# A change to a kernel

A Trainium2 kernel in raw Bass. Each change is traced through the code before it is run; then its result is given, and at the end why.

## The inputs

From the reference program:

~~~python
D_MODEL = 1024
BATCH = 1
SEQ = 256
DEPTH = 1
MIX_WIDTH = D_MODEL
HEAD_DIM = 64
SWA_Q_HEADS = 8
SWA_KV_HEADS = 2
SWA_GROUP = SWA_Q_HEADS // SWA_KV_HEADS
WINDOW = 128
BLOCK = 128
DIFF_HEADS = 4
DIFF_VDIM = 2 * HEAD_DIM
Q_BLOCK = 128
SWA_Q_COLS = SWA_Q_HEADS * HEAD_DIM
SWA_KV_COLS = SWA_KV_HEADS * HEAD_DIM
DIFF_QK_COLS = DIFF_HEADS * 2 * HEAD_DIM
DIFF_V_COLS = DIFF_HEADS * DIFF_VDIM
IN_COLS = SWA_Q_COLS + 2 * SWA_KV_COLS + 2 * DIFF_QK_COLS + DIFF_V_COLS
SWA_OUT = SWA_Q_HEADS * HEAD_DIM
DIFF_OUT = DIFF_HEADS * DIFF_VDIM
MEM_LEN = 256
CROSS_HEADS = 4
CROSS_HEAD_DIM = D_MODEL // CROSS_HEADS
D_FF = 4 * D_MODEL
ROPE_THETA = 10000.0
NORM_EPS = 1e-5
DEPTH_2 = 2
D_FF_2 = 2816
N_EVEN = (DEPTH_2 + 1) // 2
N_ODD = DEPTH_2 // 2
N_ADA = 9
EPS = 1e-6
NEG_INF = -1e30
CONV_WIDTH = 512
CONV_GROUPS = 8
CONV_TAPS = 3
MLA_HEADS = 8
MLA_NOPE = 64
MLA_ROPE = 32
MLA_V = 64
Q_LORA = 256
KV_LORA = 128
HY_IN = 3 * CONV_WIDTH + Q_LORA + KV_LORA + MLA_ROPE
def setup_inputs(seed=0):
    out = dict(first_inputs(seed))
    for name, value in second_inputs(seed + 1).items():
        if name != "x":
            out[name + "_2"] = value
    return out
def setup_inputs(seed=0):
    import zlib
    import numpy as np
    out = dict(_drawn_inputs(seed))
    spreads = {}
    factors = {'g_mix': 3.006,
     'sinks': 7.919,
     'lambda_q1': 3.711,
     'lambda_k2': 8.0,
     'g_diff': 4.324,
     'g_cross': 8.0,
     'g_mem': 8.0,
     'g_mlp': 3.185,
     'g_final': 2.747,
     'norm_g_2': 5.022,
     'final_g_2': 8.43,
     'hy_q_norm_2': 60.353,
     'hy_kv_norm_2': 64.0,
     'nsa_cmp_pe_2': 57.976,
     'nsa_gate_b_2': 64.0,
     'nsa_cmp_w1_2': 3.115}
    for name, (base, spread) in spreads.items():
        noise = np.random.default_rng([zlib.crc32(name.encode()), seed]).standard_normal(out[name].shape)
        drawn = base * np.exp(spread * noise) if base else spread * noise
        out[name] = __import__('jax').numpy.asarray(drawn.astype(out[name].dtype))
    for name, factor in factors.items():
        out[name] = (out[name] * factor).astype(out[name].dtype)
    return out
~~~

## The kernel

This version passes the check below. Parts that the changes do not touch are left out, as marked.

~~~python
import itertools
import math
from contextlib import ExitStack
import numpy as np
import concourse.bass as bass
from concourse import mybir
F32 = mybir.dt.float32
F32R = mybir.dt.float32r
I32 = mybir.dt.int32
ALU = mybir.AluOpType
ACT = mybir.ActivationFunctionType
AX = mybir.AxisListType
P = 128
S = 256
NT = S // P
D = 1024
# ... lines 17 to 22 left out
UNIT = 2048
RING = 3
WIDE = RING + 1
# ... lines 26 to 44 left out
        self.who = []
# ... lines 46 to 49 left out
        return sum(engine in w for w in self.who[:n + 1])
# ... lines 51 to 56 left out
class Plan:
    def __init__(self, A):
        self.A = A
        self.T, self.U = Turns(), Turns()
# ... lines 61 to 63 left out
        self.wide = False
# ... lines 65 to 68 left out
        self.groups = []
# ... lines 70 to 90 left out
        self.last_fill = None
# ... lines 92 to 96 left out
        self.keys_turned = []
# ... lines 98 to 100 left out
        self.slots.append(dict(n=WIDE if self.wide else RING, zc=self.zc_left))
# ... lines 102 to 105 left out
    def place_splits(self):
        last, zc = [None] * WIDE, None
        for u, s in enumerate(self.slots):
# ... lines 109 to 112 left out
            zc = s["zc"] or zc
# ... lines 114 to 123 left out
    def stage(self, kind, **kw):
        kw["kind"] = kind
        self.stages.append(kw)
        return kw
# ... lines 128 to 132 left out
        inner, self.stages = self.stages, outer
        return [("stage", st) for st in inner]
    def linear(self, w, K, N, dst, name, chunk0=0, side=None, tables=False, flush=None, lhs="a",
               blocks=None, inner=None, wide=None):
        kcs = K // P
        out, n_unit = [], 0
        head = self.edge_open is not None
# ... lines 140 to 143 left out
        for c0, w_, to in blocks:
# ... lines 145 to 148 left out
            for k0 in range(0, kcs, per):
                new, done = not whole or c0 == 0, k0 + per == kcs and (not whole or c0 + w_ == N)
                a0, a1 = (0, N) if whole else (c0, c0 + w_)
                if n_unit == wide:
                    self.wide = False
                if new:
                    u = self.unit(lambda j, k0=k0, a0=a0, a1=a1, per=per: wv[:, k0:k0 + per, a0:a1], per, a1 - a0)
                if head and not out and k0 == per:
                    post = self.edge_post(u)
                splits = self.tick(u - 1) if new and not (head and n_unit == 0) else []
                if k0 + per < kcs:
                    self.mark_w(u)
                else:
                    self.last_fill = fills[-1]
# ... lines 163 to 170 stand in the diff
                    ev.append(("tables", {}))
                if inner and n_unit in inner:
                    ev += self.nested(inner[n_unit])
                parts.append(dict(u=u, k0=k0, per=per, ev=ev, splits=splits, off=c0 - a0,
                                  width=a1 - a0, end=k0 + per == kcs))
                n_unit += 1
            out.append((c0, w_, parts, fills, to, post))
        return self.stage("linear", blocks=out, dst=dst, chunk0=chunk0, name=name, left=left, side=side, lhs=lhs)
    def out_begin(self, w, gate=None, k0=0):
        wv = w.rearrange("(k p) n -> p k n", p=P)
        last = self.groups[-1]["g"]
        return dict(w=wv, gate=gate, k0=k0, banks=[2 * ((last + 1 + nb) % 2) for nb in range(2)],
                    taken=[last - 1 + nb for nb in range(2)])
    def out_unit(self, o, k0, nb):
        return self.unit(lambda j: o["w"][:, k0:k0 + 4, 512 * nb:512 * nb + 512], 4, 512)
    def out_first(self, o, nb, tts=(0, 1)):
# ... lines 187 to 192 left out
    def out_rest(self, o):
        k0 = 4 - o["k0"]
# ... lines 195 to 199 left out
        ev = [self.ada_unit() for nb in range(2)]
# ... lines 201 to 205 left out
        return dict(acc0=acc0, low=low, host=host, banks=[[o["banks"][nb] + tt for nb in range(2)] for tt in range(NT)], gate=o["gate"])
    def edge(self, acc, scale=None, shift=None, eps=1e-6, mod=None, rescale=False, last=False):
        st = dict(acc=acc, scale=scale, shift=shift, eps=eps, mod=mod, last=last)
# ... lines 209 to 233 left out
        for who in "AD":
# ... lines 235 to 250 left out
        st, self.edge_open = self.edge_open, None
        st["turns"].append(self.rounds(2, ["D", "A"]))
        return dict(kind="edge_post", edge=st, splits=self.tick(b - 2, b + 1))
# ... lines 254 to 256 left out
        st = dict(n=n, src=src, width=width, scale=scale, shift=shift, chunk0=chunk0, eps=eps, to=to,
                  turn=len(self.T.who), need=self.last_fill)
        for who in "AD":
            self.n_squares[who] += 1
        self.n_rstd += 2
        st.update(squares=dict(self.n_squares), rstd=[self.n_rstd - 1, self.n_rstd])
# ... lines 263 to 265 left out
        for who in "AD":
# ... lines 267 to 269 left out
    def norm_turn(self, st, col0=0, width=None, **to):
        st = dict(st, col0=col0, width=width or st["width"], lo0=self.norm_rounds, hi0=self.n_hi, **to)
# ... lines 272 to 277 left out
        self.stage("norm_turn", **st)
        return st
    def norm_split(self, st):
        self.stage("norm_split", **st)
    def gate(self, layer, m):
        self.n_gates += 1
        self.ada_needed(layer, m)
        last = max(self.ada_done[layer, 2 * m + i] for i in range(2))
# ... lines 286 to 292 stand in the diff
        for c in range(c0, c0 + 4):
            self.left[c] = ("T", r[(c - c0) // 2])
        self.stage("o_T", chunk0=c0, rounds=r, ready=ready, n=n)
    def o_turn_tiles(self, c0, ready, n=None):
        r = self.rounds(2, "AD")
        for c in range(c0, c0 + 4):
            self.left[c] = ("tile", r)
        self.stage("o_T", chunk0=c0, rounds=r, ready=ready, n=n, tiles=True)
# ... lines 301 to 304 left out
    def ada_unit(self):
        out = []
        for m in list(self.ada_open):
            m["age"] += 1
            out += self.ada_step(m)
        latest = self.ada_open[-1] if self.ada_open else None
        if self.ada_todo and self.ada_room >= 6 and (latest is None or latest["age"] >= self.ada_every[self.ada_n % 2]):
            out += self.ada_start()
        self.ada_room -= 1
        return out
# ... lines 315 to 343 left out
    def mlp(self, kind, w_up, w_down, n, hb, gate, name):
# ... lines 345 to 347 left out
        ups, downs = (4, 4), ((2, 2) if kind == "relu2" else (2,))
# ... lines 349 to 418 left out
        return dict(acc0=acc0, low=low, host=host, banks=[[2 * tt + nb for nb in range(2)] for tt in range(NT)],
                    gate=gate and (self.n_gates, gate[2]))
# ... lines 421 to 463 left out
def make_plan(A):
# ... lines 465 to 471 left out
    def mem_stats():
        mem.append(p.norm_stats("mem", D, ("prm", G_MEM), eps=1e-5))
# ... lines 474 to 477 left out
    p.linear(A["w_in"][0], D, 2304, "z", "w_in", tables=True, inner={3: mem_stats, 4: mem_rows, 5: mem_first})
    after_in = p.last_fill
    p.norm_split(p.norm_turn(mem[0], 4, 512, to="a", chunk0=4))
# ... lines 481 to 490 stand in the diff
        diff(1)[1]()
        p.o_turn_tiles(4, "diff")
    def early(nb, *tts):
        return lambda: p.out_first(out[0], nb, tts or (0, 1))
    def diff(tt):
        return (lambda: p.stage("diff_sums", tt=tt, fill=p.groups[2 * tt + 1]["fill"]),
                lambda: p.stage("diff_scale", tt=tt))
    def last_fill():
        return p.groups[-1]["fill"]
    def first_end():
        p.o_turn_tiles(0, "U", last_fill())
        p.out_first(out[0], 1, (1,))
    def rest_then_early():
        p.o_turn(4, "U", last_fill())
        p.out_first(out[0], 1)
    attend("first", list(p.keys_turned), A["w_out"][0], None,
# ... lines 507 to 515 stand in the diff
    p.wide, p.zc_left = True, (p.groups[-1]["fill"], 0)
    p.edge(acc, ("prm", G_MLP), eps=1e-5)
    acc = p.mlp("relu2", A["w_up"][0], A["w_down"][0], N1, HB1, None, "mlp")
    for layer in range(2):
# ... lines 520 to 522 left out
        if layer == 0:
            latents = []
            def latent_stats():
                latents.append(p.norm_stats("cq", 256, ("prm", Q_NORM), to="h"))
                latents.append(p.norm_stats("ckv", 128, ("prm", KV_NORM), chunk0=2, to="h"))
            def latent_norms():
                turned = []
                for st in latents:
                    p.norm_rows(st)
                    turned.append(p.norm_turn(st))
                for st in turned:
                    p.norm_split(st)
            def ups():
                p.linear(A["hy_w_uq_2"][0], 256, 768, "z", "uq", lhs="h")
                p.linear(A["hy_w_ukv_2"][0], 128, 1024, "z768", "ukv", lhs="h", chunk0=2)
            def pack():
                p.stage("mla_pack", after=p.last_fill)
            turned = []
# ... lines 541 to 556 stand in the diff
            p.ada_until(69)
            acc = p.out_rest(out[0])
            p.wide, p.zc_left = True, (p.groups[-1]["fill"], 1)
        else:
            turned, r_cmp = [], []
            def keys():
                p.turned("k_nsa", 2, ["A", "A"])
                turned.extend(p.keys_turned)
            def rows():
                p.turned("w_nsa", 1, ["A"])
# ... lines 567 to 584 left out
            def cmp_out():
# ... lines 586 to 589 left out
            p.linear(A["nsa_w_in_2"][0], D, 1840, "z", "nsa_in", flush=5,
                     blocks=[(1024, 512, "z"), (1536, 304, "z"), (0, 512, "z"), (512, 512, "z")],
                     inner={2: keys, 3: rows, 5: hidden, 6: turn_hid, 7: cmp_out})
# ... lines 593 to 607 left out
def attention_groups(p, which):
    spec = []
    if which == "first":
        for t in range(NT):
            spec += [dict(kind="diff", t=t, h0=h, nh=4) for h in (0, 2)]
        for t in range(NT):
            spec += [dict(kind="swa", t=t, h0=h, nh=4) for h in (0, 4)]
    elif which == "cross":
        spec = [dict(kind="cross", t=t, h0=h, nh=2) for h in (0, 2) for t in range(NT)]
    elif which == "mla":
        spec = [dict(kind="mla", t=t, h0=h, nh=4) for t in range(NT) for h in (0, 4)]
    else:
        for br in (0, 1):
            spec += [dict(kind="nsa", br=br, t=t, h0=h, nh=4) for t in range(NT) for h in (0, 4, 8, 12)]
        spec += [dict(kind="cmp", t=t, h0=h, nh=8) for h in (0, 8) for t in range(NT)]
    first = len(p.groups)
    for i, g in enumerate(spec):
        g["g"] = first + i
        g["psum"] = g["kind"] in ("swa", "diff", "mla", "cross")
        p.n_taken += not g["psum"]
        g["taken"] = p.n_taken
        g["nk"] = S if g["kind"] == "cross" else (NC if g["kind"] == "cmp" else (g["t"] + 1) * P)
        nkc = 1 if g["kind"] == "cmp" else g["nk"] // P
        heads = {"diff": [0, 2], "cmp": [0, 1]}.get(g["kind"], list(range(g["nh"])))
        g["turn"] = [(h, kc) for h in heads for kc in range(nkc)]
        g["nkc"] = nkc
    p.groups += spec
    return spec
def attention_turns(p, spec, nest):
    inner = {}
    for i in range(len(spec) + 3):
        if 1 <= i <= len(spec):
            g = spec[i - 1]
            n = (len(g["turn"]) + 3) // 4
            g["rounds"] = [p.T.add("A") for k in range(n)]
            if g["kind"] in ("diff", "cmp"):
                p.mixed += 1
                g["mixed"] = p.mixed
        if 2 <= i < len(spec) + 2:
            spec[i - 2]["fill"] = p.U.add("D")
        if i in nest:
            inner[i] = [st for what, st in p.nested(nest[i])]
    return inner
def build(nc, A, out):
    p = make_plan(A)
    ctx = ExitStack()
    with ctx:
# ... lines 655 to 670 left out
        kz = sb("kz", [12, S])
# ... lines 672 to 674 left out
        gbc = sb("gbc", [D])
# ... lines 676 to 722 left out
        with nc.sbuf_tensor("zc", [P, NT, 2048], F32) as zc:
            pass
        wide = sb("wide", [2, UNIT], F32R)
# ... lines 726 to 730 left out
        ps = ctx.enter_context(nc.psum_tensor("ps", [P, 8, 512], F32))
# ... lines 732 to 743 left out
        t_ready, t_act, t_dve = sem("t_ready"), sem("t_act"), sem("t_dve")
# ... lines 745 to 766 left out
        cmp_r, cmp_rhi, cmp_rlo = sem("cmp_rows"), sem("cmp_rows_hi"), sem("cmp_rows_lo")
        gl_ready, gates_ready, stored = sem("gate_logits"), sem("gates_ready"), sem("stored")
        T, U = p.T, p.U
# ... lines 770 to 773 left out
        def wait_emptied(eng, turns, n, j=0):
            n_ = n(j if isinstance(j, int) else 2)
            for who, s in (("A", t_act if turns is T else u_act), ("D", t_dve if turns is T else u_dve)):
                if who in turns.who[n_]:
                    eng.wait_ge(s, at(j, lambda j: turns.emptied(who, n(j))))
# ... lines 779 to 805 left out
        def src_of(st):
            return {"mem": zc[:, :, 0:D], "cq": z[:, :, 1536:1792], "ckv": z[:, :, 1792:1920]}[st["src"]]
        def norm_dst(st):
# ... lines 809 to 817 stand in the diff
        def part(tt):
            return sp[:, tt, 512:1024]
        def flat(t):
# ... lines 821 to 836 left out
        def transposes(st):
            items, dst = [], []
            def pair(src, c0, to):
                items.append([(src[:, tt, c0 + k * P:c0 + (k + 1) * P], k * S + tt * P, P)
                              for k in range(2) for tt in range(NT)])
                if to is not None:
                    dst.append([(to, 0, P, 0, 512)])
            def shared_keys(c0, k0):
                items.append([(z[:, tt, c0:c0 + P], tt * P, P) for tt in range(NT)])
                dst.append([(kz[HD * (i % 2):HD * (i % 2) + HD, k0 + i:k0 + i + 1, :], HD * (i // 2), HD, 0, S)
                            for i in range(4)])
            kind = st["kind"]
            if kind == "qk1":
                for r in range(4):
                    pair(z, 256 * r + (0 if r < 2 else 256), qT[:, 2 * r:2 * r + 2, :])
                shared_keys(512, 0)
                for r in range(2):
                    pair(z, 1280 + 256 * r, None)
# ... lines 855 to 864 stand in the diff
                    items.append([(src[:, tt, (2 * r + k) * 96:(2 * r + k + 1) * 96], k * S + tt * P, P)
                                  for k in range(2) for tt in range(NT)])
                    dst.append([(to[0:96, 2 * r:2 * r + 2, :], 0, 96, 0, 512)])
            elif kind == "q_nsa":
                for r in range(2):
                    c0 = st["c0"] + 256 * r
                    pair(z, c0, qT[:, c0 // P:c0 // P + 2, :])
            elif kind == "k_nsa":
                pair(z, 1024, kz[:, 8:10, :])
# ... lines 874 to 903 left out
        def wait_hi(act, u):
# ... lines 905 to 907 left out
            if p.slots[u]["zc"]:
                fill, conv = p.slots[u]["zc"]
# ... lines 910 to 936 left out
        def _(sy):
            for tt in range(NT):
                sy.dma_start(x[:, tt], A["x"][0, tt * P:(tt + 1) * P, :]).then_inc(x_loaded[tt], 16)
            for u, (src, a, b, _) in enumerate(p.units):
                slot = u % RING
                if u == RING:
                    sy.dma_start(zc[:, :, 0:D], A["mem"][0].rearrange("(t p) d -> p t d", p=P)).then_inc(mem_loaded, 16)
# ... lines 944 to 962 left out
        def _(pe):
# ... lines 964 to 967 left out
            def turn(t, items, rows=P):
                wait_free(pe, T, lambda j: t)
# ... lines 970 to 986 left out
            def norm_turn(st):
# ... lines 988 to 995 left out
                early = range(min(2, len(st["rounds"])))
                for r in early:
                    wait_free(pe, T, lambda j: st["rounds"][r])
                    some(r, 0)
                pe.wait_ge(xn_dve, st["xn"]["D"])
                for r, t in enumerate(st["rounds"]):
                    if r not in early:
                        wait_free(pe, T, lambda j: t)
                        some(r, 0)
                    some(r, 1).then_inc(t_ready, 1)
            def edge_turns(st, tt):
                for q, (t, who, s) in enumerate(zip(st["turns"][tt], "DA", (xn_dve, xn_act))):
                    pe.wait_ge(s, st["xn"][who][tt])
# ... lines 1009 to 1016 left out
            def wait_left(st, k, tt):
# ... lines 1018 to 1022 left out
                elif kind == "tile":
                    wait_emptied(pe, T, lambda j: n[tt])
# ... lines 1025 to 1028 left out
                elif kind == "T":
                    wait_emptied(pe, T, lambda j: n)
                else:
                    pe.wait_ge(conv_done, n)
            def linear(st):
# ... lines 1034 to 1084 left out
            def ada_out(m):
                t = m["t"]
                pe.wait_ge(ada_sum, m["n"] + 1)
                wait_free(pe, T, lambda j: t)
# ... lines 1089 to 1093 left out
            def mlp(st):
                hb = st["hb"]
                def body(j):
                    for what, e, get in events(st, j):
# ... lines 1098 to 1123 left out
                        elif what == "down":
                            use(lambda j: e["u"])
                            wait_emptied(pe, T, lambda j: e["t"])
# ... lines 1127 to 1149 left out
            def turns_of(st):
# ... lines 1151 to 1160 left out
                else:
                    wait_emptied(pe, U, lambda j: st["after"])
# ... lines 1163 to 1166 left out
            def wait_taken(n):
                if p.groups[n]["psum"]:
                    pe.wait_ge(p_ready, n + 1)
                else:
                    pe.wait_ge(s_taken, p.groups[n]["taken"])
            def attend(st):
                gs = st["groups"]
                for t in st["turned"]:
                    wait_emptied(pe, T, lambda j: t)
                if st["which"] == "first":
# ... lines 1177 to 1183 stand in the diff
                    nk, t, h0, kind = g["nk"], g["t"], g["h0"], g["kind"]
                    q = slice(t * P, (t + 1) * P)
                    if kind == "cmp":
# ... lines 1187 to 1236 left out
                def values(g):
                    n, t, h0, kind, f = g["g"], g["t"], g["h0"], g["kind"], g["fill"]
                    for tr in g["rounds"]:
                        wait_emptied(pe, T, lambda j: tr)
# ... lines 1241 to 1248 left out
                    heads = [h for h, kc in g["turn"] if kc == 0]
                    for i, h in enumerate(heads):
                        if kind == "swa":
                            dv, v0, zt = HD, 640 + HD * (h0 // 4), z
                        elif kind == "diff":
                            dv, v0, zt = P, 1792 + P * (h0 + i), z
                        elif kind == "cross":
                            dv, v0, zt = S, D + S * (h0 + i), zc
                        elif kind == "mla":
                            dv, v0, zt = HD, 768 + P * (h0 + i) + HD, z
                        else:
                            dv, v0, zt = HD, D + 256 * (1 + g["br"]) + P + HD * (h0 // 8), z
                        for kc in range(g["nkc"]):
# ... lines 1262 to 1271 stand in the diff
                        turn_probs(gs[i - 1])
                    for inner in st["nest"].get(i, ()):
                        handle(inner)
# ... lines 1275 to 1285 left out
            def out_first(st):
# ... lines 1287 to 1291 left out
            def out_rest(st):
# ... lines 1293 to 1300 left out
            def cmp_hid(st):
                for kv, (u, t) in enumerate(zip(st["units"], st["rounds"])):
                    pe.wait_ge(cmp_rlo, kv + 1)
                    use(lambda j: u)
                    wait_free(pe, T, lambda j: t)
# ... lines 1306 to 1310 left out
            def cmp_turn(st):
                for kv, t in enumerate(st["rounds"]):
                    wait_emptied(pe, T, lambda j: st["hid"][kv])
                    turn(t, [(hid_rows[0:32, kv, :], 0, 32)])
            def cmp_out(st):
                for kv, t in enumerate(st["rounds"]):
                    wait_emptied(pe, T, lambda j: st["turned"][kv])
                    wait_free(pe, T, lambda j: t)
# ... lines 1319 to 1324 left out
                    last.then_inc(t_ready, 1)
            def gate(st):
                pe.wait_ge(t_dve, T.emptied("D", st["last"]))
# ... lines 1328 to 1334 stand in the diff
        def _(act):
            def rows(dst, r0, n, src):
                act.dma_start(dst[r0:r0 + n], src).then_inc(prm_loaded, 16)
# ... lines 1338 to 1378 left out
            def edge_columns(st, tt):
# ... lines 1380 to 1394 left out
                wait_emptied(act, T, lambda j: t0)
# ... lines 1396 to 1398 left out
                act.wait_ge(t_act, T.emptied("A", t1))
                edge_high(4, 4, tt)
            def edge(st):
                late, b = st.get("late", []), st.get("b")
# ... lines 1403 to 1425 left out
            def edge_post(st):
                late, b = st["edge"]["late"], st["edge"]["b"]
# ... lines 1428 to 1449 left out
            def norm_split(st):
                w = st["width"]
                for r, t in enumerate(st["rounds"]):
                    m = min(2, w // P - 2 * r)
                    wait_emptied(act, T, lambda j: t)
# ... lines 1455 to 1458 left out
            waiting = []
            def ada_ask(m=None):
                while waiting:
                    ada_load(waiting.pop(0))
                if m:
                    waiting.append(m)
            def ada_loaded_by(m):
                if any(w["n"] == m["n"] and w["h"] == m["q0"] // 4 for w in waiting):
                    ada_ask()
            def ada_load(m):
                if m["scores"]:
                    act.wait_ge(s_ready, m["scores"])
                    act.wait_ge(nlo_ready, m["norms"])
                if m["n"] and m["h"]:
                    act.wait_ge(ada_sum, m["n"])
                elif m["n"]:
                    act.wait_ge(ada_mid, (KC - 1) * (m["n"] - 1) + 5)
                h, c0 = m["h"], m["b"] * ADA_W
                wv = A["ada_w_2"][m["layer"]].rearrange("(k p) n -> p k n", p=P)
                act.dma_start(araw[h], wv[:, 4 * h:4 * h + 4, c0:c0 + ADA_W]).then_inc(ada_loaded[h], 16)
            def linear(st):
                for n0, w, parts, fills, to, post in st["blocks"]:
                    if post:
                        handle(post)
                    for part in parts:
                        if not (post and part["end"]):
                            split_hi(act, part["splits"])
                            ada_ask()
                        for tt in range(NT if part["end"] else 0):
                            if post and tt == 1:
                                split_hi(act, part["splits"])
                                ada_ask()
                            act.wait_ge(u_ready, fills[tt] + 1)
                            bank = ubank(fills[tt])[:, 0:w]
                            if to == "conv":
                                c = n0 // P + 2 * tt
                                dst, bank = zcf[:, c:c + 2, :], bank.rearrange("p (a b) -> p a b", b=S)
                            elif to == "zc":
                                dst = zc[:, tt, n0:n0 + w]
                            else:
                                off = n0 + (768 if to == "z768" else 0)
                                dst = z[:, tt, off:off + w]
                            act.activation(dst, bank, ACT.Copy).then_inc(u_act, 1)
                        for what, m in part["ev"]:
                            if what == "ada_in":
                                ada_ask(m)
                            elif what == "ada_q" and m["q0"] % 4 == 0:
                                ada_loaded_by(m)
                            elif what == "tables":
                                tables()
                            elif what == "stage":
                                handle(m)
# ... lines 1511 to 1548 left out
            def turns_of(st):
# ... lines 1550 to 1555 left out
            def o_T(st):
                if st["ready"] == "diff":
                    act.wait_ge(gdiff_ready, 1)
                for r, t in enumerate(st["rounds"]):
                    to, b = o_columns(st, r)
                    act.wait_ge(t_ready, t + 1)
                    act.activation(aT[to], tbank(t).rearrange("p (a b) -> p a b", b=b), ACT.Copy,
                                   scale=gdiff[:, 0:1] if st["ready"] == "diff" else 1.0).then_inc(t_act, 1)
            def exps(g):
                n, kind = g["g"], g["kind"]
                sb_ = n % 3
                act.wait_ge(m_ready, n + 1)
                if kind == "cmp":
                    v = probs(g)[:, 0:S].rearrange("p (h k) -> p h k", k=32)[:, :, 0:NC]
                    act.activation(v, v, ACT.Exp, scale=SWA_SCALE).then_inc(p_ready, 1)
                    return
                scale = {"cross": CROSS_SCALE, "mla": MLA_SCALE}.get(kind, SWA_SCALE)
                if kind == "swa":
                    act.activation(dsk[:, sb_, 1, :], dsk[:, sb_, 0, :], ACT.Exp)
                for h in range(g["nh"]):
                    v = probs(g)[:, h * S:h * S + g["nk"]]
                    src = sbank(n)[:, h * S:h * S + g["nk"]] if g["psum"] else v
                    ins = act.activation(v, src, ACT.Exp, bias=negm[:, sb_, h:h + 1], scale=scale,
                                         accum_out=sums[:, sb_, h:h + 1])
                ins.then_inc(p_ready, 1)
# ... lines 1581 to 1584 left out
                    act.activation(pT[:, g["g"] % 2, 4 * r:4 * r + m, :].rearrange("p a b -> p (a b)"),
                                   tbank(t)[:, 0:m * P], ACT.Copy).then_inc(t_act, 1)
# ... lines 1587 to 1594 stand in the diff
                        if i >= 3:
                            act.wait_ge(u_ready, gs[i - 3]["fill"] + 1)
                        probs_out(g)
                    for inner in st["nest"].get(i, ()):
                        handle(inner)
            def out_first(st):
                split_hi(act, st["splits"])
            def out_rest(st):
# ... lines 1603 to 1607 left out
            def conv(st):
                act.wait_ge(conv_y, 1)
                act.activation(aT[:, 0:4, :], zcf[:, 4:8, :], ACT.Copy).then_inc(conv_hi, 1)
            def cmp_rows(st):
                wait_emptied(act, T, lambda j: st["keys"])
# ... lines 1613 to 1620 left out
            def cmp_hid(st):
# ... lines 1622 to 1625 left out
            def gate(st):
                act.wait_ge(t_ready, st["t"] + 1)
                if st["n"] > 1:
                    act.wait_ge(gate_kept, 16 * (st["n"] - 1))
                act.activation(grow[0:8, :], tbank(st["t"])[0:8, 0:P], ACT.Copy).then_inc(t_act, 1)
# ... lines 1631 to 1637 stand in the diff
        @block.vector
        def _(dve):
            steps = [0]
# ... lines 1641 to 1671 left out
            def edge_gain_first(st, tt, nb):
                dve.wait_ge(gain_loaded, 16)
                dve.wait_ge(x_ready, st["added"][tt][nb])
                dve.tensor_tensor(gained(tt, nb), half(x, tt, nb), gbc[:, 512 * nb:512 * nb + 512], ALU.mult).then_inc(x_ready, 1)
# ... lines 1676 to 1720 left out
            def edge(st):
# ... lines 1722 to 1724 left out
                if st["mod"]:
                    layer, k = st["mod"]
                    dve.wait_ge(t_dve, T.emptied("D", st["mod_last"]))
# ... lines 1728 to 1738 left out
                low, ahead = st["low"]["splits"][st["low"]["skip"]:], st["low"].get("ahead")
# ... lines 1740 to 1777 left out
            def edge_post(st):
                edge = st["edge"]
                late, b = edge["late"], edge["b"]
# ... lines 1781 to 1887 left out
            def linear(st):
                jobs = []
                if st["side"] is not None:
                    dve.wait_ge(trig_ready, 1)
                    wait_emptied(dve, U, lambda j: st["side"])
                    jobs = rope_first()
                for n0, w, parts, fills, to, post in st["blocks"]:
                    if post:
                        handle(post)
                    for part in parts:
                        split_lo(dve, part["splits"])
                        for job in jobs[:2]:
                            job()
                        jobs = jobs[2:]
                        for what, m in part["ev"]:
                            if what == "ada_q":
                                ada_terms(m)
                        for what, m in part["ev"]:
                            if what == "ada_out":
                                ada_out(m)
                            elif what == "tables":
                                tables()
                            elif what == "stage":
                                handle(m)
                for job in jobs:
                    job()
            def mlp(st):
                nk = st["hb"] // P
                def body(j):
                    for what, e, get in events(st, j):
                        if what in ("up", "down") and not e.get("later"):
                            split_lo(dve, e["splits"])
                        if what == "hidT":
                            to, k0 = slice(e["tt"] * P, (e["tt"] + 1) * P), e["base"]
                            dve.wait_ge(t_act, T.emptied("A", e["t"]))
                            dve.tensor_tensor(hTl[:, k0:k0 + nk, to], tbank(e["t"])[:, 0:nk * P].rearrange("p (a b) -> p a b", b=P),
                                              hT[:, k0:k0 + nk, to].bitcast(F32), ALU.subtract).then_inc(t_dve, 1)
                        elif what == "hidP":
                            hi, lo = [t[:, 2 * e["pair"]:2 * e["pair"] + 2, :].rearrange("p a b -> p (a b)") for t in (hT, hTl)]
                            dve.wait_ge(t_act, T.emptied("A", e["t"]))
# ... lines 1928 to 1948 left out
            def turns_of(st):
# ... lines 1950 to 1955 left out
            def o_T(st):
                for r, t in enumerate(st["rounds"]):
                    to, b = o_columns(st, r)
                    bank = tbank(t).rearrange("p (a b) -> p a b", b=b)
                    dve.wait_ge(t_act, T.emptied("A", t))
# ... lines 1961 to 1966 left out
            def smax(g, prev):
                n, nh, nk, kind, t = g["g"], g["nh"], g["nk"], g["kind"], g["t"]
                b = n % 3
                dve.wait_ge(s_ready, n + 1)
                if prev is not None and not g["psum"]:
                    dve.wait_ge(t_ready, prev["rounds"][-1] + 1)
                if kind == "cmp":
                    full = probs(g)[:, 0:S]
                    link(dve.memset(full, 0.0))
                    s_ = full.rearrange("p (h k) -> p h k", k=32)[:, :, 0:NC]
                    ps_ = sbank(n)[:, 0:S].rearrange("p (h k) -> p h k", k=32)[:, :, 0:NC]
                    mask = cneg[:, t, :]
                else:
                    s_ = probs(g)[:, 0:nh * S].rearrange("p (h k) -> p h k", k=S)[:, :, 0:nk]
                    ps_ = sbank(n)[:, 0:nh * S].rearrange("p (h k) -> p h k", k=S)[:, :, 0:nk]
                    mask = causal[:, 0:S] if t else causal[:, P:S]
                if g["psum"]:
                    s_ = ps_
                else:
                    dve.tensor_tensor(s_, ps_, mask.unsqueeze(1).broadcast_to([P, nh, s_.shape[2]]),
                                      ALU.add).then_inc(s_taken, 1)
                    dve.wait_ge(s_taken, g["taken"])
                link(dve.tensor_reduce(rmax[:, b, 0:nh], s_, AX.X, ALU.max))
                if kind == "cmp":
                    dve.tensor_tensor(s_, s_, rmax[:, b, 0:nh].unsqueeze(2).broadcast_to([P, nh, NC]),
                                      ALU.subtract).then_inc(m_ready, 1)
                    return
                scale = {"cross": CROSS_SCALE, "mla": MLA_SCALE}.get(kind, SWA_SCALE)
                ins = dve.tensor_scalar(negm[:, b, 0:nh], rmax[:, b, 0:nh], -scale, None, ALU.mult)
                if kind == "swa":
                    h0 = g["h0"]
                    link(ins)
                    link(dve.tensor_tensor(negm[:, b, 0:4], negm[:, b, 0:4], nsink[:, h0:h0 + 4], ALU.min))
                    ins = dve.tensor_tensor(dsk[:, b, 0, :], sink[:, h0:h0 + 4], negm[:, b, 0:4], ALU.add)
                ins.then_inc(m_ready, 1)
            def after(g):
# ... lines 2003 to 2035 left out
            def o_out(g):
# ... lines 2037 to 2049 left out
                if kind == "cmp" or g.get("br") == 1:
# ... lines 2051 to 2053 left out
                if to is not o:
                    dve.wait_ge(u_dve, U.emptied("D", f))
                    dve.tensor_tensor(o, o, to, ALU.add).then_inc(o_stored, 1)
# ... lines 2057 to 2064 stand in the diff
                    if 1 <= i <= len(gs):
                        g = gs[i - 1]
                        if i >= 4:
                            dve.wait_ge(u_dve, U.emptied("D", gs[i - 4]["fill"]))
                        after(g)
                    for inner in st["nest"].get(i, ()):
                        handle(inner)
            def out_first(st):
                if st["nb"] == 0:
                    split_lo(dve, st["splits"])
            def out_rest(st):
                split_lo(dve, st["first"])
                split_lo(dve, st["splits"][:1])
            def diff_sums(st):
# ... lines 2079 to 2084 left out
            def diff_scale(st):
# ... lines 2086 to 2090 left out
            def conv_taps(st):
                wait_emptied(dve, U, lambda j: st["after"] - 1)
                wait_emptied(dve, U, lambda j: st["after"])
                def each(f):
                    for k in range(4):
# ... lines 2096 to 2106 stand in the diff
                dve.tensor_tensor(zcf[:, 4:8, :], zcf[:, 0:4, :], zcf[:, 8:12, :], ALU.mult).then_inc(conv_y, 1)
                dve.wait_ge(conv_hi, 1)
                dve.tensor_tensor(aTl[:, 0:4, :], zcf[:, 4:8, :], aT[:, 0:4, :].bitcast(F32), ALU.subtract).then_inc(conv_done, 1)
            def mla_pack(st):
                wait_emptied(dve, U, lambda j: st["after"])
# ... lines 2112 to 2127 left out
            def cmp_rows(st):
                wait_emptied(dve, U, lambda j: st["after"])
                dve.tensor_tensor(gates[:, :, :], z[:, :, 1792:1840], gateb[:, :].unsqueeze(1).broadcast_to([P, NT, 48]),
                                  ALU.add).then_inc(gl_ready, 1)
                wait_emptied(dve, T, lambda j: st["keys"])
# ... lines 2133 to 2147 left out
            def cmp_hid(st):
                for units in st["splits"]:
                    split_lo(dve, units)
            def cmp_turn(st):
# ... lines 2152 to 2154 left out
            def cmp_out(st):
# ... lines 2156 to 2170 left out
            def handle(st):
                if st["kind"] in table:
                    table[st["kind"]](st)
# ... lines 2174 to 2180 stand in the diff
                handle(st)
        @block.gpsimd
        def _(pool):
# ... lines 2184 to 2245 left out
            pool.dma_start(gbc[:, :], A["g_final"].partition_broadcast(P)).then_inc(gain_loaded, 16)
            def rms(st):
                n = st["n"]
                for tt, (who, squares) in enumerate((("A", ss_act), ("D", ss_dve))):
                    pool.wait_ge(squares, st["squares"][who])
# ... lines 2251 to 2279 left out
            def gate(st):
                scr = gate_rows[st["n"] - 1]
                pool.wait_ge(t_act, T.emptied("A", st["t"]))
# ... lines 2283 to 2285 left out
                pool.dma_start(gbc[:, :], scr.partition_broadcast(P)).then_inc(gbc_loaded, 16)
            def handle(st):
# ... lines 2288 to 2315 left out
                elif st["kind"] == "attend":
# ... lines 2317 to 2321 left out
                    pool.wait_ge(s_ready, st["groups"][-1]["g"] + 1)
                    g_step(pool.memset(vcb, 0.0))
                    g_step(pool.memset(kz[HD:P, 0:8:2, :], 0.0))
                    pool.memset(kz[0:HD, 1:8:2, :], 0.0).then_inc(kz_zero, 1)
# ... lines 2326 to 2339 left out
    A = {name: nc.dram_tensor("in_" + name, a.shape, mybir.dt.from_np(a.dtype), kind="ExternalInput").ap()
         for name, a in arrays.items()}
# ... lines 2342 to 2345 left out
~~~

## The check

Each version is built for the chip and then run in the instruction-level simulator with its race detector on. The run must end, and the outputs must be finite and agree with the reference within bounds. A version can fail by a data race, a semaphore race, a deadlock, NaN or inf, wrong values, a read of memory that it has not written, or a refusal by the build. The simulator fills memory that was never written with NaN and refuses most reads of bytes that still belong to an earlier tile.

## Change 1, to the kernel above

~~~diff
--- before.py
+++ after.py
@@ -163,8 +163,8 @@
                     if done:
                         self.used[u] = ("u", fills[-1] + 1)
                 ev = [] if head and n_unit == 0 else self.ada_unit()
-                if head and n_unit == 1 and flush == 3 and wide is None:
-                    ev += self.ada_unit()
+                if head and n_unit in (1, 2) and flush == 3 and wide is None:
+                    ev += self.ada_unit() + self.ada_unit()
                 if n_unit == flush:
                     ev += self.ada_flush()
                 if tables and n_unit == 4:
@@ -286,7 +286,7 @@
         self.stage("gate", last=last, t=self.T.add("A"), need=self.x_ready, n=self.n_gates, layer=layer, m=m)
     def turned(self, kind, n, who, **kw):
         r = self.rounds(n, who)
-        self.keys_turned = r[-2:]
+        self.keys_turned = r
         return self.stage(kind, rounds=r, after=self.last_fill, **kw)
     def o_turn(self, c0, ready, n=None):
         r = self.rounds(2, "AD")
@@ -481,10 +481,16 @@
     p.linear(A["w_ckv"][0], D, 2 * D, "zc", "w_ckv", side=after_in, flush=7, lhs="ha")
     p.turned("qk1", 7, ["A", "D", "A", "D", "D", "A", "D"])
     out = []
-    def attend(which, turned, w, gate, nest, k0=0):
-        groups = attention_groups(p, which)
+    heads = {}
+    def attend_head(which, turned, ahead):
+        heads[which] = dict(groups=attention_groups(p, which), ahead=ahead)
+        p.stage("attend_head", which=which, turned=list(turned), **heads[which])
+    def attend(which, turned, w, gate, nest, k0=0, late=None):
+        head = heads.get(which, dict(ahead=0))
+        groups = head.get("groups") or attention_groups(p, which)
         out[:] = [dict(p.out_begin(w, gate, k0), half=groups[len(groups) // 2 - 1])]
-        p.stage("attend", which=which, turned=turned, groups=groups, nest=attention_turns(p, groups, nest))
+        p.stage("attend", which=which, turned=turned, groups=groups, nest=attention_turns(p, groups, nest),
+                head=which in heads, ahead=head["ahead"], late=late)
     def first_half(n=None):
         return lambda: p.o_turn(0, "U" if n is None else "nsa", out[0]["half"]["fill"] if n is None else n)
     def diff_end():
@@ -507,9 +513,16 @@
            {4: diff(0)[0], 5: diff(0)[1], 6: diff(1)[0], 7: diff_end, 8: early(0), 9: early(1, 0), 10: first_end}, 4)
     p.ada_until(6)
     p.edge(p.out_rest(out[0]), ("prm", G_CROSS), eps=1e-5)
-    p.linear(A["w_cq"][0], D, D, "z", "w_cq", flush=3)
-    p.turned("qk_cross", 8, ["A", "D"] * 4)
-    attend("cross", list(p.keys_turned), A["w_co"][0], None, {4: first_half(), 5: early(0), 6: rest_then_early})
+    cross, late = [], {}
+    def cross_turn(qs, ks, who):
+        p.turned("qk_cross", len(qs) + len(ks), who, qs=qs, ks=ks)
+        cross.extend(p.keys_turned)
+    def cross_rest():
+        p.turned("qk_cross", 2, "DD", qs=(2, 3), ks=())
+        late[2] = p.keys_turned
+    p.linear(A["w_cq"][0], D, D, "z", "w_cq", flush=3,
+             inner={1: lambda: cross_turn((), (0, 1), "AD"), 2: lambda: cross_turn((0, 1), (2, 3), "ADAD")})
+    attend("cross", cross, A["w_co"][0], None, {0: cross_rest, 4: first_half(), 5: early(0), 6: rest_then_early}, late=late)
     p.ada_every = (4,4)
     p.ada_until(65)
     acc = p.out_rest(out[0])
@@ -541,16 +554,20 @@
             def turn_q():
                 p.turned("q_mla", 4, ["A", "D"] * 2)
                 turned.extend(p.keys_turned)
-            def turn_k_taps():
                 p.turned("k_mla", 4, ["A", "D"] * 2)
                 turned.extend(p.keys_turned)
-                p.stage("conv_taps", after=p.last_fill)
+            def mla_head():
+                for i in range(2):
+                    p.stage("conv_taps", after=p.last_fill, phase=i)
+                attend_head("mla", turned, 2)
+                for i in range(2, 4):
+                    p.stage("conv_taps", after=p.last_fill, phase=i)
             def conv_last():
                 p.stage("conv", after=after_in)
                 p.left[0:4] = [("conv", 1)] * 4
             p.linear(A["hy_w_in_2"][0], D, 1952, "z", "hy_in", flush=3, wide=2,
                      blocks=[(1536, 416, "z")] + [(c0, 512, "conv") for c0 in (0, 512, 1024)],
-                     inner={1: latent_stats, 2: latent_norms, 3: ups, 4: pack, 5: turn_q, 6: turn_k_taps})
+                     inner={1: latent_stats, 2: latent_norms, 3: ups, 4: pack, 5: turn_q, 6: mla_head})
             after_in = p.last_fill
             attend("mla", turned, A["hy_w_out_2"][0], (p.n_gates + 1, 1.0),
                    {1: lambda: p.gate(layer, 5), 4: conv_last, 5: early(0), 6: rest_then_early})
@@ -809,9 +826,11 @@
             return {"cq": xn[:, :, 0:256], "ckv": xn[:, :, 256:384]}.get(st["src"], xn[:, :, :])
         zcf = zc[:, :, :].rearrange("p t (a b) -> p (t a) b", b=S)
         kfull = xn[:, :, 0:768]
-        third = {"swa": z[:, 0, 768:1792], "diff": z[:, 0, 768:1792], "mla": zc[:, 1, 1024:2048]}
+        third = {"swa": z[:, 0, 768:1792], "diff": z[:, 0, 768:1792], "mla": zc[:, 1, 1024:2048], "cross": z[:, 0, 1024:2048]}
         def probs(g):
             n = g["g"] % 3
+            if n == 2 and g.get("second"):
+                return gbc[:, :]
             return sp[:, n, :] if n < 2 else third.get(g["kind"], z[:, 0, 0:1024])
         def hid(tt):
             return sp[:, tt, 0:512]
@@ -855,10 +874,10 @@
                     dst.append([(kz[HD * c:HD * c + HD, 4 + 4 * r + c:4 + 4 * r + c + 3:2, :], HD * c, HD, 0, 512)
                                 for c in range(2)])
             elif kind == "qk_cross":
-                for r in range(4):
+                for r in st["ks"]:
+                    pair(zc, 256 * r, kz[:, 2 * r:2 * r + 2, :])
+                for r in st["qs"]:
                     pair(z, 256 * r, qT[:, 2 * r:2 * r + 2, :])
-                for r in range(4):
-                    pair(zc, 256 * r, kz[:, 2 * r:2 * r + 2, :])
             elif kind in ("q_mla", "k_mla"):
                 src, to = (z, qT) if kind == "q_mla" else (kfull, kz)
                 for r in range(4):
@@ -1177,7 +1196,10 @@
                     pe.wait_ge(masks_set, 3)
                 if st["which"] == "nsa":
                     pe.wait_ge(kz_zero, 1)
-                def scores(g):
+                def scores(i):
+                    g = gs[i]
+                    for t in (st.get("late") or {}).get(i, ()):
+                        wait_emptied(pe, T, lambda j: t)
                     n = g["g"]
                     if n >= 2:
                         wait_taken(n - 2)
@@ -1262,10 +1284,14 @@
                             last = pe.matmul(o[:, i * dv:(i + 1) * dv], pT[:, n % 2, i * g["nkc"] + kc, :],
                                              zt[:, kc, v0:v0 + dv], start=kc == 0, stop=kc == g["nkc"] - 1)
                     last.then_inc(u_ready, 1)
-                scores(gs[0])
+                if not st.get("head"):
+                    scores(0)
+                if st["kind"] == "attend_head":
+                    scores(1)
+                    return
                 for i in range(len(gs) + 3):
-                    if i + 1 < len(gs):
-                        scores(gs[i + 1])
+                    if i + 1 < len(gs) and not (i == 0 and st["head"]):
+                        scores(i + 1)
                     if 2 <= i < len(gs) + 2:
                         values(gs[i - 2])
                     if 1 <= i <= len(gs):
@@ -1328,7 +1354,7 @@
                 turn(st["t"], [(mod[:, st["layer"], 8 * st["m"]:8 * st["m"] + 8], 0, P)])
             table = dict(params=params, edge=edge, edge_post=edge_post, gate=gate, norm_turn=norm_turn, linear=linear, mlp=mlp, qk1=turns_of, qk_cross=turns_of,
                          q_mla=turns_of, k_mla=turns_of, q_nsa=turns_of, k_nsa=turns_of, w_nsa=turns_of,
-                         o_T=turns_of, attend=attend, out_first=out_first, out_rest=out_rest, cmp_hid=cmp_hid, cmp_turn=cmp_turn, cmp_out=cmp_out)
+                         o_T=turns_of, attend=attend, attend_head=attend, out_first=out_first, out_rest=out_rest, cmp_hid=cmp_hid, cmp_turn=cmp_turn, cmp_out=cmp_out)
             for st in p.stages:
                 handle(st)
         @block.scalar
@@ -1465,6 +1491,12 @@
             def ada_loaded_by(m):
                 if any(w["n"] == m["n"] and w["h"] == m["q0"] // 4 for w in waiting):
                     ada_ask()
+            waiting = []
+            def ada_ask(m=None):
+                while waiting:
+                    ada_load(waiting.pop(0))
+                if m:
+                    waiting.append(m)
             def ada_load(m):
                 if m["scores"]:
                     act.wait_ge(s_ready, m["scores"])
@@ -1587,8 +1619,12 @@
             def attend(st):
                 gs = st["groups"]
                 act.wait_ge(t_ready, st["turned"][-1] + 1)
+                if st["kind"] == "attend_head":
+                    for g in gs[0:st["ahead"]]:
+                        exps(g)
+                    return
                 for i in range(len(gs) + 3):
-                    if i < len(gs):
+                    if st["ahead"] <= i < len(gs):
                         exps(gs[i])
                     if 1 <= i <= len(gs):
                         g = gs[i - 1]
@@ -1631,7 +1667,7 @@
             table = dict(edge=edge, edge_post=edge_post, gate=gate, norm_stats=norm_stats, norm_rows=norm_rows, norm_split=norm_split,
                          linear=linear, mlp=mlp, qk1=turns_of, qk_cross=turns_of,
                          q_mla=turns_of, k_mla=turns_of, q_nsa=turns_of, k_nsa=turns_of, w_nsa=turns_of, o_T=o_T,
-                         attend=attend, conv=conv, cmp_rows=cmp_rows, cmp_hid=cmp_hid,
+                         attend=attend, attend_head=attend, conv=conv, cmp_rows=cmp_rows, cmp_hid=cmp_hid,
                          out_first=out_first, out_rest=out_rest)
             for st in p.stages:
                 handle(st)
@@ -2057,8 +2093,12 @@
             def attend(st):
                 gs = st["groups"]
                 dve.wait_ge(t_ready, st["turned"][-1] + 1)
+                if st["kind"] == "attend_head":
+                    for g in gs[0:st["ahead"]]:
+                        smax(g, None)
+                    return
                 for i in range(len(gs) + 3):
-                    if i < len(gs):
+                    if st["ahead"] <= i < len(gs):
                         smax(gs[i], gs[i - 3] if i >= 3 else None)
                     if i >= 3:
                         o_out(gs[i - 3])
@@ -2096,11 +2136,15 @@
                         n = step(f(k, zcf[:, k, :], tmp[:, k // 2, (k % 2) * S:(k % 2 + 1) * S],
                                    [prm[:, CONV_W + 4 * t + k:CONV_W + 4 * t + k + 1] for t in range(3)]))
                     dve.wait_ge(v_done, n)
-                each(lambda k, u, t, w: dve.tensor_tensor(t, zcf[:, 4 + k, :], u, ALU.mult))
-                each(lambda k, u, t, w: dve.tensor_scalar(u, t, w[2], None, ALU.mult))
-                for i in (1, 0):
+                def tap(i):
                     each(lambda k, u, t, w: dve.scalar_tensor_tensor(u[:, 2 - i:S], t[:, 0:S - 2 + i], w[i], u[:, 2 - i:S],
                                                                      ALU.mult, ALU.add))
+                if st["phase"] == 0:
+                    each(lambda k, u, t, w: dve.tensor_tensor(t, zcf[:, 4 + k, :], u, ALU.mult))
+                elif st["phase"] == 1:
+                    each(lambda k, u, t, w: dve.tensor_scalar(u, t, w[2], None, ALU.mult))
+                else:
+                    tap(3 - st["phase"])
             def conv(st):
                 wait_emptied(dve, U, lambda j: st["after"] - 1)
                 wait_emptied(dve, U, lambda j: st["after"])
@@ -2174,7 +2218,7 @@
             table = dict(edge=edge, edge_post=edge_post, norm_stats=norm_stats, norm_rows=norm_rows, norm_split=norm_split,
                          linear=linear, mlp=mlp, qk1=turns_of, qk_cross=turns_of,
                          q_mla=turns_of, k_mla=turns_of, q_nsa=turns_of, k_nsa=turns_of, w_nsa=turns_of, o_T=o_T,
-                         attend=attend, diff_sums=diff_sums, diff_scale=diff_scale, conv=conv, conv_taps=conv_taps, out_first=out_first,
+                         attend=attend, attend_head=attend, diff_sums=diff_sums, diff_scale=diff_scale, conv=conv, conv_taps=conv_taps, out_first=out_first,
                          out_rest=out_rest, cmp_rows=cmp_rows, cmp_hid=cmp_hid,
                          cmp_turn=cmp_turn, cmp_out=cmp_out, mla_pack=mla_pack)
             for st in p.stages:
~~~

### Trace

1. The hunks, in order.
 - `linear`: at units 1 and 2 of a flush-3 head linear with `wide` None, two extra `ada_unit()` calls each.
 - `turned`: `keys_turned` becomes all rounds.
 - `attend_head`, `heads`, `late`: new plan fields.
 - Cross: the eight q/k transposes split into `"AD"`, `"ADAD"` and a nested `"DD"`.
 - MLA: `conv_taps` split in four phases around `attend_head`.
 - `probs`: cross third buffer moves to `z[:, 0, 1024:2048]`; `gbc` if `second`.
 - `transposes`: reads `ks`, then `qs`.
 - PE: `scores(i)`, the late wait, and the head return.
 - ACT: `waiting`/`ada_ask` defined again.
 - ACT and DVE: `ahead` groups, phase code, table entries.

2. Extra ada units. Each call lowers `ada_room` and may start or step a tile. `ada_step` and `ada_start` are left out. ACT handles `ada_in` through the `waiting` list and DVE runs `ada_q` before `ada_out`, so more events in one part keep their order. No fault is shown.

3. `keys_turned = r`. The first attend now waits on seven rounds instead of two. `emptied` is a running count over `T.who` for each engine, so earlier rounds are met no later than the last two, one of ACT and one of DVE. `k_nsa` has two rounds and `w_nsa` one, so those are unchanged. Closed.

4. MLA head on PE. The head stage has no `"head"` key, so it issues `scores(0)` and `scores(1)`. The attend has `head=True`: it skips `scores(0)` and the one at i=0, then at i=1 issues `scores(2)`. Groups are 12..15, each scored once. Group 12 waits for taken(10), group 13 for taken(11), both cross groups. Banks 0-3 held the MLP sums, but the q/k turns follow the norm that read them.

5. MLA head on DVE and ACT. `ahead=2`: `smax` and `exps` run for 12 and 13 in the head, then from i=2. Probabilities go to `sp[:, 0]` and `sp[:, 1]`. Conv phases 2 and 3 run after the head's `smax` and read `tmp`. Whether `tmp` shares bytes with `sp` is in left-out lines. Group 14 uses `zc[:, 1, 1024:2048]`, chunks 12..15 of `zcf`, while conv uses 0..11.

6. Conv phases. Phase 0 multiplies, phase 1 scales by `w[2]`, phase 2 gives `tap(1)`, phase 3 `tap(0)`. That is the old order (1, 0), and `dve.wait_ge(v_done, n)` closes every `each`. Closed.

7. Cross data. `w_cq` has four units; block 0 ends at unit 1, block 1 at unit 3. Inner 1 transposes zc chunks for `kz` 0..3, inner 2 `kz` 4..7 and z columns 0..511, whose fills end at unit 1. Cross groups 8 and 9 use heads 0 and 1, q chunks 0..3. Group 10 uses heads 2 and 3; `late[2]` holds the rounds made at nest 0, and PE handles nest 0 before `scores(2)` at i=1. Group 8 has n%3=2 and writes z columns 1024..2047, not the columns that late transposes read. The indices hold.

8. What does `rounds(n, who)` do with a string? Its body is left out, but its callers fix the meaning. `o_turn` calls `self.rounds(2, "AD")`, and ACT's `o_T` does `.then_inc(t_act, 1)` on both rounds. DVE then waits `T.emptied("A", t)` before it reads each. The count is `sum(engine in w for w in self.who[:n + 1])`. If the string were indexed, round 0 would be "A" and round 1 "D": A would be counted once while ACT increments twice. The running count would then be off by one for every later turn. The passing code therefore needs each of the two rounds to carry the whole string "AD", emptied by both engines.

9. Where one engine per round is meant and the engine changes between rounds, the passing code gives lists: `["D", "A"]` in the edge, `["A", "D"] * 4` in `qk_cross`, `["A", "D"] * 2` in MLA. The new calls pass `"AD"` and `"ADAD"`. By step 8 the cross rounds at inner 1 and 2 get `who` "AD" or "ADAD", each naming both engines. `"DD"` still names only DVE.

10. Consequence. PE's `wait_emptied` tests `if who in turns.who[n_]`, so it expects both a `t_act` and a `t_dve` increment per round, six rounds in all. The bodies of ACT's and DVE's `turns_of` are left out.
 - If they choose by membership, as `wait_emptied` and `Turns` do, both engines wait only for `t_ready` and copy the same PSUM bank to the same `kz`/`qT` bytes. Nothing between the two copies orders them.
 - If they choose by equality with "A" or "D", neither copies and PE waits for ever.
 
 Neither reading gives the intended alternation.

11. PSUM side of the first reading. The Trainium skill's PSUM page says two engines on one bank and quadrant at once collide, reads against reads included. A copy of `[P, 512]` fp32 covers one whole bank over all quadrants, so the two copies conflict there too, beside the double write to SBUF.

12. Remaining places. The second `ada_ask` rebinding has one list shared by all its closures, so it is harmless. `second` is never set in printed lines. `attend_head` is in the PE, ACT and DVE tables. Whether `m["scores"]` counts groups now added early is in left-out lines.

13. Weighing. The string `who` fault is met first, in `w_cq` of the first layer, on every schedule. The membership idiom printed twice in the kernel favours both engines copying, a race on `kz`, `qT` and the bank. A deadlock is the second candidate. The head and late parts trace cleanly where printed. The forecast is a data race.

Verdict before the run: it fails with a data race (chance of passing: 20 in 100).

### Result

The version failed with a data race.

~~~text
PsumBankConflict: PSUM bank conflict (core 0): DVE READ(ps) and the earlier Activation READ(ps) both use PSUM bank 7, partitions 0-31, and nothing orders them: the earlier instruction is Activation instruction #173 and engine DVE is only synchronized with Activation instructions through #172.
Prior Instruction I-9252 : ACT Activation wait:S[t_ready]>=42 out=[dt.float32@kz_set:[[3072, 128], [1, 512]]] in=[dt.float32@ps_set+3584:[[4096, 128], [1, 512]], 0, 1, 0] func=ActivationFunctionType.Copy  update:S[t_act]++1
Current Instruction I-11716 : DVE TensorCopy wait:S[t_ready]>=42 out=[dt.float32@kz_set:[[3072, 128], [1, 512]]] in=[dt.float32@ps_set+3584:[[4096, 128], [1, 512]]]  update:S[t_dve]++1
~~~

## Trying a fix

Steps 8 to 10 found this fault. Activation #173 and the DVE TensorCopy both wait `t_ready` >= 42 and copy bank 7 to the same `kz` bytes: one round owned by both engines. `cross_turn` must hand `rounds` a list; the string `"DD"` is the same slip.

~~~diff
--- before.py
+++ after.py
@@ -516,8 +516,8 @@
     cross, late = [], {}
     def cross_turn(qs, ks, who):
-        p.turned("qk_cross", len(qs) + len(ks), who, qs=qs, ks=ks)
+        p.turned("qk_cross", len(qs) + len(ks), list(who), qs=qs, ks=ks)
         cross.extend(p.keys_turned)
     def cross_rest():
-        p.turned("qk_cross", 2, "DD", qs=(2, 3), ks=())
+        p.turned("qk_cross", 2, ["D", "D"], qs=(2, 3), ks=())
         late[2] = p.keys_turned
     p.linear(A["w_cq"][0], D, D, "z", "w_cq", flush=3,
~~~

With lists, each cross round names one engine, as in the former `["A", "D"] * 4`, so one copy empties the bank and `wait_emptied` counts one increment. List lengths match the rounds: 2, 4 and 2. The remaining risk is a fault hidden until now in the MLA head: `tmp` against `sp[:, 0]` and `sp[:, 1]`, or `m["scores"]` counting groups not yet scored. Both rest on left-out lines, so passing is about even. Chance of passing: 50 in 100.

The patched version passed the check.

The run confirms that one engine per round removes the conflict in the simulator; the patched version was not run on a chip. The patch cures the fault and keeps the split cross turns. It gives up nothing of the change. The `"DD"` hunk was not tested alone: that string names only DVE, so under a membership test it changes no owner. The repeated `ada_ask` is harmless by step 12 and could be dropped.

## Why change 1 failed

The rule that decides is in the message: accesses of two engines to one PSUM bank in the same 32-partition quadrant must be ordered. The Trainium skill's PSUM page says the same and counts reads against reads. Before the change, the list `["A", "D"] * 4` gave each cross round a single reader, so no order between the two engines was needed within a round. In `o_T`, where both read, DVE first waits on `t_act`. A chip would likely be harmed: that page reports error 1004 and wrong data for colliding reads.

The trace in hindsight. The forecast was right, and by the real cause. Step 8 decided it: the `"AD"` of `o_turn` fixed what a string means, and step 11 named the read against read conflict. Six rounds were affected, 2 at inner 1 and 4 at inner 2. Step 10 left two readings of the unseen `turns_of`; the message settles it for both engines copying. Step 5 left `tmp` against `sp` open and step 12 left `m["scores"]`. The patched version keeps those parts and passed, so neither fails the check. Steps 2 and 4 leaned in part on left-out lines. Step 2 is also too broad: DVE's `linear` runs every `ada_q` of a part before any `ada_out`, so only the order within each kind is kept. Step 7 overstates what group 8 writes: with `nh=2` its `exps` fill z columns 1024..1535, half of that buffer, and its conclusion stands.

To carry over. When a per-round engine list is replaced by a string, check from the other callers whether a string is taken whole or item by item, and then which engines will read that PSUM bank and, where there are two, what orders them.
